# A change to a kernel

A Trainium2 kernel in raw Bass. Each change is traced through the code before it is run; then its result is given, and at the end why.

## The inputs

From the reference program:

~~~python
D_MODEL = 1024
BATCH = 1
SEQ = 512
DEPTH = 2
CHUNK = 64
N_A = max(1, DEPTH // 2)
N_B = DEPTH - N_A
GDN_HEADS = 8
GDN_HEAD_DIM = 128
GDN_WIDTH = GDN_HEADS * GDN_HEAD_DIM
CONV_WIDTH = 4
SB_HEADS = 16
SB_HEAD_DIM = 64
SB_WIDTH = SB_HEADS * SB_HEAD_DIM
Q_BLOCK = 128
EPS = 1e-6
DEPTH_2 = 1
HEAD_DIM = 64
MIX_WIDTH = D_MODEL
FOURIER_WIDTH = MIX_WIDTH // 2
ATTN_WIDTH = MIX_WIDTH - FOURIER_WIDTH
N_FOURIER_GROUPS = FOURIER_WIDTH // HEAD_DIM
N_SLOTS = ATTN_WIDTH // HEAD_DIM
DILATED_CONFIGS = ((128, 1), (512, 4), (2048, 16))
N_CFG = len(DILATED_CONFIGS)
N_ATTN_HEADS = N_SLOTS * N_CFG
QKV_WIDTH = N_ATTN_HEADS * HEAD_DIM
IN_WIDTH = 2 * FOURIER_WIDTH + 3 * QKV_WIDTH + ATTN_WIDTH
SPLIT_POINTS = tuple(int(p) for p in np.cumsum([FOURIER_WIDTH, FOURIER_WIDTH, QKV_WIDTH, QKV_WIDTH, QKV_WIDTH]))
NORM_EPS = 1e-6
MASK_VALUE = -1e30
_drawn_inputs = setup_inputs
def setup_inputs(seed=0):
    out = dict(first_inputs(seed))
    for name, value in second_inputs(seed + 1).items():
        if name != "x":
            out[name + "_2"] = value
    return out
def setup_inputs(seed=0):
    import zlib
    import numpy as np
    out = dict(_drawn_inputs(seed))
    spreads = {}
    factors = {'norm_g': 7.386,
     'b_ada': 2.792,
     'o_gain_a': 8.0,
     'kv_norm_g': 8.0,
     'b_ada_kv': 8.0,
     'k_gain': 8.0,
     'q_gain_b': 8.0,
     'norm_w_2': 6.51,
     'q_norm_w_2': 8.0,
     'k_norm_w_2': 8.0}
    for name, (base, spread) in spreads.items():
        noise = np.random.default_rng([zlib.crc32(name.encode()), seed]).standard_normal(out[name].shape)
        drawn = base * np.exp(spread * noise) if base else spread * noise
        out[name] = __import__('jax').numpy.asarray(drawn.astype(out[name].dtype))
    for name, factor in factors.items():
        out[name] = (out[name] * factor).astype(out[name].dtype)
    return out
~~~

## The kernel

This version passes the check below. Parts that the changes do not touch are left out, as marked.

~~~python
from contextlib import ExitStack
import numpy as np
import concourse.bass as bass
from concourse import mybir
F32 = mybir.dt.float32
F32R = mybir.dt.float32r
BF16 = mybir.dt.bfloat16
I32 = mybir.dt.int32
ALU = mybir.AluOpType
ACT = mybir.ActivationFunctionType
LN_EXP = "natural_log_exp_and_others"
T, D = 512, 1024
KD = D // 128
NT = T // 128
HG, CH = 8, 64
# ... lines 16 to 28 left out
def constants():
# ... lines 30 to 45 left out
    for n, b in enumerate(LEVELS):
        even = np.arange(CH)[(np.arange(CH) // b) % 2 == 0][None, :]
# ... lines 48 to 78 left out
def mixer_stack(nc, x, c, norm_g, w_ada, b_ada, w_in_a, conv_w_a, a_log_a, dt_bias_a, o_gain_a, w_out_a,
# ... lines 80 to 82 left out
    with ctx:
        def sb(name, shape, dt=F32, scope=None):
            return (scope or ctx).enter_context(nc.sbuf_tensor(name, shape, dt))
# ... lines 86 to 99 left out
        gt = sb("gt", [128, 16, 32])
# ... lines 101 to 103 left out
        def C(name):
            return cs[:, _C[name][0]:_C[name][1]]
        ident, ones, onesbd, tri = C("ident"), C("ones"), C("onesbd"), C("tri")
        epsc = C("eps")
        with ExitStack() as scope:
            whi = sb("whi", [128, 2, 2048], F32R, scope)
            wlo = sb("wlo", [128, 2, 2048], F32R, scope)
# ... lines 111 to 124 left out
                yst = sb("yst", [128, 2, 512], F32, s2)
            scan_scope = ExitStack()
            Sst = sb("Sst", [128, HG, 128], F32, scan_scope)
            Sgl = sb("Sgl", [128, HG, 128], F32, scan_scope)
            vnew = sb("vnew", [128, HG, 128], F32, scan_scope)
            osb = sb("osb", [128, HG, 128], F32, scan_scope)
            scan_scope.close()
# ... lines 132 to 141 stand in the diff
            with ExitStack() as s2:
                ada_a = sb("ada_a", [128, 4, 2048], F32, s2)
            with ExitStack() as s2:
                hA_hi = sb("hA_hi", [128, KD, T], F32R, s2)
                hA_lo = sb("hA_lo", [128, KD, T], F32R, s2)
            with ExitStack() as s2:
                xa = sb("xa", [128, HG, NT, 2, CH], F32, s2)
# ... lines 149 to 152 left out
            qkvT = sb("qkvT", [128, 24, T], F32, A)
# ... lines 154 to 164 left out
            V = sb("V", [128, NT, HG, 128], F32, A)
            ogain = sb("ogain", [128, 128], F32, A)
        with ExitStack() as B:
# ... lines 168 to 170 left out
            zsT = sb("zsT", [128, KD, T], F32, B)
            att_b = sb("att_b", [128, 2, 1280], F32, B)
            ybt = sb("ybt", [128, 2, 512], F32, B)
            after0 = sb("after0", [128, 384], F32, B)
            sb("pad_b", [128, KD * T - 3968], F32, B)
# ... lines 176 to 223 left out
        ps = ctx.enter_context(nc.psum_tensor("ps", [128, 8, 512], F32))
        dense = [ps[:, b, :] for b in range(4)]
        XT, attnT = xa[:, :, :, 0, :], xa[:, :, :, 1, :]
# ... lines 227 to 264 left out
        G_A, G_GDN, G_B, G_KB, G_QB, G_C, G_QA2, G_KA2, G_QB2, G_KB2 = 0, 1, 17, 18, 26, 34, 35, 39, 43, 51
# ... lines 266 to 278 left out
        conv_step, conv_done, silu_done, zs_done, qkn_done = (sem(n) for n in (
            "conv_step", "conv_done", "silu_done", "zs_done", "qkn_done"))
        gate_dve, gate_act, gate_pe, gz_done = (sem(n) for n in ("gate_dve", "gate_act", "gate_pe", "gz_done"))
        (v_tp, v_evac, k_tp, k_evac, g_bc, kkqk, eg_t, dm_done, dec_done, qd_done, attn_done, nt_done, xt1_done, xin_done,
         x_evac, yi_init, y_full, yi_done, xn_full, w_full, w_evac, dve_step) = (sem(n) for n in (
# ... lines 284 to 302 left out
        bat_done, rb_kept, kd_evac, xt_init = (sem(n) for n in ("bat_done", "rb_kept", "kd_evac", "xt_init"))
        gated_sums, sta_full, sta_done, yf_step = (sem(n) for n in ("gated_sums", "sta_full", "sta_done", "yf_step"))
        os_done, mc_done, rh_read = sem("os_done"), sem("mc_done"), sem("rh_read")
# ... lines 306 to 314 left out
        def v_stage(n):
            return (pT2 if n in (6, 7) else yst if n in (2, 3, 10, 11) else vst)[:, n % 2, :]
        def heads(ap):
            return ap.rearrange("p (i h) -> p i h", h=HG)
        def shares():
            return gt[:, 7:9, :].rearrange("p a b -> p (a b)")
        def out_bank(b, t):
# ... lines 322 to 327 stand in the diff
        def logits(n, j, at=0):
            return ps[:, 3 * (n % 2) + (0, 1, 2, 2)[j], (256 if j == 3 else 0) + at:(256 if j == 3 else 0) + 512 - 128 * j]
        def later_logits(n):
            return ps[:, 3 * (n % 2) + 1:3 * (n % 2) + 3, 0:384]
        def later_att(n):
            return att(n, 512).rearrange("p (b n) -> p b n", b=2)
        def even(ap, b):
            return ap.rearrange("p i (n two b) -> p i n two b", two=2, b=b)[:, :, :, 0, :]
        def odd(ap, b):
            return ap.rearrange("p i (n two b) -> p i n two b", two=2, b=b)[:, :, :, 1, :]
# ... lines 338 to 411 left out
        def _(pool):
# ... lines 413 to 418 left out
            with pool.Fori(1, 6) as i:
                for s in range(2):
                    pool.wait_ge(hi_ready, i * 2 + (s + 1))
                    pool.tensor_tensor(wlo[:, s, :], raw[:, s, :], whi[:, s, :].bitcast(F32),
                                       ALU.subtract).then_inc(lo_ready, 1)
            for d in (D_Z, D_Z + 1):
                for s in range(2):
# ... lines 426 to 432 stand in the diff
            pool.wait_ge(cz_done, 1)
            pool.wait_ge(cact_ready, 1)
            pool.tensor_copy(cactz[:, :, 23:24], cact[:, :].unsqueeze(2)).then_inc(cz_done, 1)
# ... lines 436 to 443 stand in the diff
                        pool.wait_ge(attn_done, h - 1)
# ... lines 445 to 464 stand in the diff
                z = zs[:, t, :].rearrange("p (h n) -> p h n", h=HG)
                pool.tensor_tensor(z, z, ogain[:, :].unsqueeze(1).broadcast_to([128, HG, 128]),
                                   ALU.mult).then_inc(gz_done, 1)
            pool.wait_ge(gate_act, 9)
            for j in range(1, 2 * NT):
                if j < 2 * NT - 1:
                    for g in range(2):
                        hs = slice(4 * g, 4 * g + 4)
                        pool.wait_ge(s_done, 2 * (j - 1) + g + 1)
                        decay = gt[:, 12 + j % 2, 8 * (j // 2) + 4 * g:8 * (j // 2) + 4 * g + 4]
                        pool.tensor_tensor(Sgl[:, hs, :], Sst[:, hs, :], decay.unsqueeze(2).broadcast_to([128, 4, 128]),
                                           ALU.mult).then_inc(sg_done, 1)
                if j % 2 == 0:
                    i = j // 2 - 1
                    for g in range(2):
                        hs = slice(4 * g, 4 * g + 4)
                        pool.wait_ge(os_done, 2 * i + g + 1)
                        pool.tensor_tensor(osb[:, hs, :], osb[:, hs, :],
                                           zs[:, i, 512 * g:512 * g + 512].rearrange("p (h n) -> p h n", h=4),
                                           ALU.mult).then_inc(y_done, 1)
# ... lines 485 to 487 left out
            for d in range(D_OUTB, len(blocks)):
                if d == D_OUT2 + 1:
# ... lines 490 to 494 left out
                    for grp, sums in ((0, qA), (1, qB)):
                        for hp in range(4):
# ... lines 497 to 500 left out
                            if grp:
                                pool.tensor_tensor(sums[:, hp, :].rearrange("p (r a) -> p r a", r=NCLS),
                                                   sums[:, hp, :].rearrange("p (r a) -> p r a", r=NCLS),
                                                   g.rearrange("p (a r) -> p r a", r=NCLS),
                                                   ALU.mult).then_inc(gated_sums, 1)
                            else:
                                pool.tensor_tensor(sums[:, hp, :], sums[:, hp, :], g, ALU.mult).then_inc(gated_sums, 1)
# ... lines 508 to 515 left out
        def _(act):
# ... lines 517 to 607 left out
            A(wba_hi[:, :, :], wba[:, :, :], ACT.Copy).then_inc(wba_split, 1)
# ... lines 609 to 614 left out
            def qkv_block(i):
                for s in range(2):
                    act.wait_ge(raw_loaded[s], (i + (load_of["dense", 0] + 2)) * 16)
                    act.wait_ge(dense_full, i * 4 + (2 * s + 2))
                    A(whi[:, s, :], raw[:, s, :], ACT.Copy).then_inc(hi_ready, 1)
# ... lines 620 to 632 left out
            def z_silu(b):
                for t in range(NT):
                    act.wait_ge(dense_full, 4 * (D_Z + b) + t + 1)
                    A(zs[64:128, t, 512 * b:512 * b + 512], dense[t][0:64, :], ACT.Silu)
                    A(zs[0:64, t, 512 * b:512 * b + 512], dense[t][64:128, :], ACT.Silu).then_inc(zs_done, 1)
# ... lines 638 to 643 left out
            act.wait_ge(gate_dve, 2)
            A(gt[:, 2, :], gt[:, 0, :], ACT.Abs).then_inc(gate_act, 1)
            A(gt[:, 3, :], gt[:, 1, :], ACT.Exp, scale=-1.0).then_inc(gate_act, 1)
            A(gt[:, 14, 0:8], alog[:, :], ACT.Exp).then_inc(gate_act, 1)
            act.wait_ge(gate_act, 1)
            A(gt[:, 2, :], gt[:, 2, :], ACT.Exp, scale=-1.0).then_inc(gate_act, 1)
            act.wait_ge(gate_act, 4)
            A(gt[:, 4, :], gt[:, 2, :], ACT.Ln, bias=1.0).then_inc(gate_act, 1)
# ... lines 652 to 658 left out
            act.wait_ge(gate_dve, 11)
            A(gt[:, 10, :], gt[:, 7, :], ACT.Exp).then_inc(gate_act, 1)
            A(gt[:, 11, :], gt[:, 8, :], ACT.Exp).then_inc(gate_act, 1)
            A(gt[:, 12, :], gt[:, 12, :], ACT.Exp).then_inc(gate_act, 1)
            A(gt[:, 13, :], gt[:, 13, :], ACT.Exp).then_inc(gate_act, 1)
            qk_root(8)
            qk_squares(12, 13)
            qk_root(10)
            qk_squares(14, 15)
            qk_root(12)
# ... lines 669 to 706 stand in the diff
                n = 2 * i + g
                act.wait_ge(o_full, n + 1)
                if i:
                    act.wait_ge(y_tp, n - 1)
                A(osb[:, 4 * g:4 * g + 4, :], ps[:, 4 + g, :].rearrange("p (h n) -> p h n", h=4),
                  ACT.Copy).then_inc(o_evac, 1)
# ... lines 713 to 722 left out
                A(oss[:, 0, g, 0:4], oss[:, 0, g, 0:4], ACT.Ln, scale=1.0 / 128, bias=epsc).then_inc(or_done, 1)
                act.wait_ge(or_done, 2 * n + 1)
                A(oss[:, 0, g, 0:4], oss[:, 0, g, 0:4], ACT.Exp, scale=-0.5).then_inc(or_done, 1)
            def scaled(i, g):
                act.wait_ge(or_done, 2 * (2 * i + g) + 2)
                for k in range(4):
                    last = A(osb[:, 4 * g + k, :], osb[:, 4 * g + k, :], ACT.Copy, scale=oss[:, 0, g, k:k + 1])
                last.then_inc(os_done, 1)
            def y_hi(i):
                for g in range(2):
                    n = 2 * i + g
                    act.wait_ge(y_tp, n + 1)
                    A(yA_hi[:, 4 * g:4 * g + 4, 128 * i:128 * i + 128],
                      ps[:, 6 + g, :].rearrange("p (h n) -> p h n", h=4), ACT.Copy).then_inc(yhi_done, 1)
            act.wait_ge(w_full, HG)
# ... lines 738 to 889 left out
            def window_exps(grp, keep, splits, beside=None, last=None):
                for n in range(16):
                    hp, t = divmod(n, 4)
                    for e in range(2):
# ... lines 894 to 897 left out
                        A(p2[:, n % 2, 256 * e:256 * e + 256], sc2[:, n % 2, 256 * e:256 * e + 256], ACT.Exp,
                          scale=-1.0, bias=nmx[:, grp, t, 2 * hp + e:2 * hp + e + 1],
# ... lines 900 to 969 left out
        def _(dve):
            STT, TT, copy = dve.scalar_tensor_tensor, dve.tensor_tensor, dve.tensor_copy
# ... lines 972 to 994 left out
            def norm(n0, r, mul, shift, hi, lo):
                def low(k):
                    dve.wait_ge(hhi_ready, n0 + k + 1)
                    dve.wait_ge(u_ready, n0 + k + 1)
                    if shift is None:
                        TT(lo[:, k, :], tmpu[:, k % 2, :], hi[:, k, :].bitcast(F32), ALU.subtract).then_inc(hlo_ready, 1)
                    else:
                        STT(lo[:, k, :], tmpu[:, k % 2, :], mods[:, shift + k:shift + k + 1],
                            hi[:, k, :].bitcast(F32), ALU.add, ALU.subtract).then_inc(hlo_ready, 1)
                for k in range(KD):
                    if n0 + k >= 2:
                        dve.wait_ge(hlo_ready, n0 + k - 1)
                    STT(tmpu[:, k % 2, :], xT[:, k, :], mul[:, k:k + 1], r,
                        ALU.mult, ALU.mult).then_inc(u_ready, 1)
# ... lines 1009 to 1014 left out
            def conv_tile(i, j):
# ... lines 1016 to 1019 left out
                dve.tensor_scalar(y, src, tap(3), None, ALU.mult).then_inc(conv_step, 1)
                for n in (1, 2):
                    dve.wait_ge(conv_step, i * 12 + (3 * j + n))
                    STT(y[:, n:], src[:, 0:T - n], tap(3 - n), y[:, n:], ALU.mult, ALU.add).then_inc(conv_step, 1)
                dve.wait_ge(conv_step, i * 12 + (3 * j + 3))
                STT(y[:, 3:], src[:, 0:T - 3], tap(0), y[:, 3:], ALU.mult, ALU.add).then_inc(conv_done, 1)
# ... lines 1026 to 1034 left out
            def lengths(t0, t1):
                for t in range(t0, t1):
                    dve.wait_ge(r_ready, G_GDN + t + 1)
                    STT(qkvT[:, t, :], qkvT[:, t, :], 128.0 ** -0.5 if t < HG else 1.0, rbuf[:, (G_GDN + t) % 2, :],
                        ALU.mult, ALU.mult).then_inc(qkn_done, 1)
# ... lines 1040 to 1044 left out
            TT(heads(gt[:, 0, :]), ba[:, :, 8:16], dtb[:, :].unsqueeze(1).broadcast_to([128, NT, HG]),
               ALU.add).then_inc(gate_dve, 1)
            copy(heads(gt[:, 1, :]), ba[:, :, 0:8]).then_inc(gate_dve, 1)
            dve.wait_ge(gate_act, 5)
            STT(gt[:, 15, :], gt[:, 0, :], 0.0, gt[:, 4, :], ALU.max, ALU.add).then_inc(gate_dve, 1)
            dve.wait_ge(gate_dve, 3)
            STT(heads(gt[:, 5, :]), heads(gt[:, 15, :]), -1.0, gt[:, 14, 0:8].unsqueeze(1).broadcast_to([128, NT, HG]),
                ALU.mult, ALU.mult).then_inc(gate_dve, 1)
            dve.tensor_scalar(gt[:, 3, :], gt[:, 3, :], 1.0, None, ALU.add).then_inc(gate_dve, 1)
            dve.wait_ge(gate_dve, 5)
            dve.reciprocal(gt[:, 6, :], gt[:, 3, :]).then_inc(gate_dve, 1)
            dve.wait_ge(gate_dve, 6)
            dve.tensor_scalar(gt[:, 9, :], gt[:, 6, :], -1.0, None, ALU.mult).then_inc(gate_dve, 1)
            lengths(4, 8)
            dve.wait_ge(gate_pe, 4)
            copy(gt[:, 7, :], baps[:, 64:96]).then_inc(gate_dve, 1)
            dve.wait_ge(gate_dve, 8)
            TT(gt[:, 8, :], baps[:, 96:128], gt[:, 7, :], ALU.subtract).then_inc(gate_dve, 1)
# ... lines 1063 to 1114 stand in the diff
            TT(mods[:, 16:64].rearrange("p (u m) -> p m u", m=2), modps[:, 16:64].rearrange("p (m u) -> p m u", m=2),
               cols1[:, 40:88].rearrange("p (u m) -> p m u", m=2), ALU.add).then_inc(mods_ready, 1)
            dve.wait_ge(mods_ready, 3)
            STT(amul[:, 1, :], mods[:, 56:64], 1.0, cols1[:, 88:96], ALU.add, ALU.mult).then_inc(mods_ready, 1)
            STT(amul[:, 2, :], mods[:, 32:40], 1.0, cols1[:, 16:24], ALU.add, ALU.mult).then_inc(mods_ready, 1)
            def gated(i):
                for g in range(2):
# ... lines 1122 to 1124 left out
                    for k in range(4):
                        h = 4 * g + k
                        m = STT(osb[:, h, :], osb[:, h, :], nmx[:, 0, g, k:k + 1], zs[:, i, 128 * h:128 * h + 128],
                                ALU.mult, ALU.mult)
                    m.then_inc(y_done, 1)
            def y_low(i):
                for g in range(2):
                    n = 2 * i + g
                    dve.wait_ge(yhi_done, n + 1)
                    ys = (slice(None), slice(4 * g, 4 * g + 4), slice(128 * i, 128 * i + 128))
                    TT(yA_lo[ys], ps[:, 6 + g, :].rearrange("p (h n) -> p h n", h=4), yA_hi[ys].bitcast(F32),
                       ALU.subtract).then_inc(ylo_done, 1)
            dve.wait_ge(w_evac, HG)
            for j in range(2 * NT):
                i, c = divmod(j, 2)
                rows64 = slice(64 * c, 64 * c + 64)
                for g in range(2):
                    hs = slice(4 * g, 4 * g + 4)
                    dve.wait_ge(vn_full, 2 * j + g + 1)
                    TT(vnew[rows64, hs, :], ps[rows64, g, :].rearrange("p (h n) -> p h n", h=4),
                       gt[rows64, 6, 8 * i + 4 * g:8 * i + 4 * g + 4].unsqueeze(2).broadcast_to([64, 4, 128]),
                       ALU.mult).then_inc(vn_done, 1)
                if j < 2 * NT - 1:
                    for g in range(2):
# ... lines 1149 to 1153 left out
                        else:
                            dve.wait_ge(sg_done, 2 * (j - 1) + g + 1)
                            TT(Sst[:, hs, :], su, Sgl[:, hs, :], ALU.add).then_inc(s_done, 1)
# ... lines 1157 to 1162 left out
            def residual(d, n, gate):
                for j in range(4):
                    m = (n + j) % 8
                    dve.wait_ge(dense_full, 4 * d + j + 1)
                    STT(xT[:, m, :], dense[j], mods[:, gate + m:gate + m + 1], xT[:, m, :],
                        ALU.mult, ALU.add).then_inc(res_done, 1)
# ... lines 1169 to 1172 left out
            dve.wait_ge(r_ready, G_B + 1)
            copy(rB, rbuf[:, G_B % 2, :]).then_inc(rb_kept, 1)
# ... lines 1175 to 1244 left out
            for cc in range(2):
                for two in range(2):
                    half = slice(64 * two, 64 * two + 64)
# ... lines 1248 to 1382 left out
        def _(pe):
# ... lines 1384 to 1433 left out
            def products_t(s, t, h):
                hi, lo = unit(whi, s, "t"), unit(wlo, s, "t")
                ts = slice(128 * t, 128 * t + 128)
# ... lines 1437 to 1518 left out
            def head_sums(n, g):
                pe.wait_ge(sq_ready, n + 2)
                pe.wait_ge(ss_read, g)
# ... lines 1522 to 1532 left out
            pe.transpose(ps[:, 4, 0:104], rows[0:104, 0, :], ident[0:104, 0:104]).then_inc(cols_full, 1)
            pe.transpose(ps[:, 5, 0:122], rows[0:122, 1, :], ident[0:122, 0:122]).then_inc(cols_full, 1)
# ... lines 1535 to 1559 left out
            def gdn_sums(*tiles):
# ... lines 1561 to 1564 left out
                if tiles[0] >= 4:
                    pe.wait_ge(ss_read, g - 2)
# ... lines 1567 to 1577 left out
            for i in range(NT):
                last = pe.transpose(baps[:, 16 * i:16 * i + 16], bat[:, 128 * i:128 * i + 128], ident[0:16, 0:16])
            last.then_inc(ba_full, 1)
            dense_unit(D_Z, 1, hA, lambda t: gdn_sums(*((4, 5), (6, 7), ())[t]))
            pe.wait_ge(gate_dve, 4)
            for n, m in enumerate((tri, onesbd, C("half0"), C("half1"))):
                mm(baps[:, 64 + 32 * n:96 + 32 * n], m, gt[:, 5, :], start=True, stop=True).then_inc(gate_pe, 1)
# ... lines 1585 to 1674 stand in the diff
            late_columns()
            pe.wait_ge(x_evac, 18 * (HG // 2))
            pe.wait_ge(w_evac, HG)
            pe.wait_ge(qd_done, HG)
            pe.wait_ge(attn_done, HG)
            pe.wait_ge(mods_ready, 3)
            def y_transposes(i):
                for g in range(2):
# ... lines 1683 to 1686 left out
                    for k in range(4):
                        last = pe.transpose(ps[:, 6 + g, 128 * k:128 * k + 128], osb[:, 4 * g + k, :], C("swap"))
                    last.then_inc(y_tp, 1)
            for j in range(2 * NT):
                i, c = divmod(j, 2)
                rs, other = slice(64 * c, 64 * c + 64), slice(64 - 64 * c, 128 - 64 * c)
                cs128 = slice(128 * i + 64 * c, 128 * i + 64 * c + 64)
                for g in range(2):
                    if c == 0:
                        if i:
                            pe.wait_ge(vn_done, 2 * (j - 1) + g + 1)
                        for k in range(4):
                            h = 4 * g + k
                            for cc in range(2):
                                half = slice(64 * cc, 64 * cc + 64)
                                last = mm(ps[half, g, 128 * k:128 * k + 128], XT[half, h, i, :], V[half, i, h, :],
# ... lines 1703 to 1759 left out
            def qk(n):
                s, kt = n % 2, n // 2
                rs, other = slice(64 * s, 64 * s + 64), slice(64 - 64 * s, 128 - 64 * s)
# ... lines 1763 to 1793 left out
            def weighted(kt):
# ... lines 1795 to 1797 left out
                for j in range(NT):
                    for n in (2 * kt, 2 * kt + 1):
                        rs = slice(64 * (n % 2), 64 * (n % 2) + 64)
# ... lines 1801 to 1849 left out
            def window(grp, beside):
                pe.wait_ge(kqn_done, 24 + 16 * grp)
                def scores(n):
                    hp, t = divmod(n, 4)
                    ts = slice(128 * t, 128 * t + 128)
                    for e in range(2):
                        rs, bank = slice(64 * e, 64 * e + 64), ps[:, 4 + e, :]
# ... lines 1857 to 2038 left out
~~~

## The check

Each version is built for the chip and then run in the instruction-level simulator with its race detector on. The run must end, and the outputs must be finite and agree with the reference within bounds. A version can fail by a data race, a semaphore race, a deadlock, NaN or inf, wrong values, a read of memory that it has not written, or a refusal by the build. The simulator fills memory that was never written with NaN and refuses most reads of bytes that still belong to an earlier tile. The race detector takes semaphore waits and drains, with what follows from them, as order. Queue order serves between TensorE's matmuls and transposes, except in the row-tile case below; on another engine it does not order a compute instruction's write after an earlier compute instruction's read, whatever the distance. It also counts as data races, when nothing orders them, two engines on one PSUM bank and 32-partition quadrant, reads included; two matmuls from different row tiles of one tiling mode into one bank and quadrant; and two Pool instructions in which different Q7 cores both read or both write the same 16 partitions, the cores being counted from each operand's start partition. A wait on an engine's compute instruction covers its earlier compute instructions. Most reads of SBUF or PSUM bytes last written under another tensor's name are refused, padding included.

## Change 1, to the kernel above

~~~diff
--- before.py
+++ after.py
@@ -132,10 +132,10 @@
         with ExitStack() as scope:
             egt = sb("egt", [128, 2, 512], F32, scope)
             dec = sb("dec", [128, 2, 4, CH], F32, scope)
-            ntm = sb("ntm", [128, 2, 4, CH], F32, scope)
-            xin = sb("xin", [128, 2, 4, CH], F32, scope)
+            ntm = sb("ntm", [128, 4, 4, CH], F32, scope)
+            xin = sb("xin", [128, 4, 4, CH], F32, scope)
             yib = sb("yib", [128, 2, 2, 4, CH], F32, scope)
-            kbg = sb("kbg", [128, 2, 4, 128], F32, scope)
+            kbg = sb("kbg", [128, 4, 4, 128], F32, scope)
         hold = sb("hold", [128, 12288])
         assert hold is not None
         with ExitStack() as A:
@@ -322,6 +322,15 @@
             return ps[:, t if b == 0 else (4, 6, 0, 1)[t], :]
         def tiles64(ap):
             return ap[:, 0:256].rearrange("p (i n) -> p i n", i=NT)
+        def half_bank(bank, s):
+            return ps[:, bank, 256 * s:256 * s + 256].rearrange("p (i n) -> p i n", i=NT)
+        Y_BANK, X_BANK, XT_BANK, W_BANK = 0, 1, 2, 6
+        def v_bank(h):
+            return 1 if h == 1 else 4
+        def k_bank(h):
+            return 2 if h == 1 else 5
+        def g_bank(h):
+            return 0 if h == 0 else 3
         off = {0: 0, 1: 512, 2: 896, 3: 1152}
         def att(n, at=0, end=1280):
             return att_a[:, n % 5, at:end] if n % 5 < 3 else att_b[:, n % 5 - 3, at:end]
@@ -426,7 +435,7 @@
                     split_lo(d, s)
             identb = C("id64").unsqueeze(1).broadcast_to([128, NT, CH])
             def restore(p, lv, s):
-                pool.tensor_copy(yib[:, s, lv % 2, :, :], identb).then_inc(yi_init, 1)
+                pool.tensor_copy(yib[:, s, (p + lv) % 2, :, :], identb).then_inc(yi_init, 1)
             pool.wait_ge(cst_loaded, 16)
             pool.wait_ge(hlo_ready, KD)
             pool.memset(cactz[:, :, :], 0.0).then_inc(cz_done, 1)
@@ -436,8 +445,7 @@
             pool.wait_ge(dense_full, 4 * D_OUTA)
             for h in range(HG):
                 pool.tensor_copy(XT[:, h, :, :], identb).then_inc(xt_init, 1)
-            pool.wait_ge(gate_dve, 8)
-            for p in range(HG // 2):
+            def masked_sums(p):
                 for s in range(2):
                     h = 2 * p + s
                     if p:
@@ -445,20 +453,31 @@
                     pool.tensor_tensor(dec[:, s, :, :], C("decmask").unsqueeze(1).broadcast_to([128, NT, CH]),
                                        heads(gt[:, 7, :])[:, :, h].unsqueeze(2).broadcast_to([128, NT, CH]),
                                        ALU.subtract).then_inc(mc_done, 1)
-                for lv in range(2):
-                    for s in range(2):
-                        if p:
-                            pool.wait_ge(xn_full, 10 * (p - 1) + 2 * (4 - lv) + s + 1)
-                        restore(p, lv, s)
+            def decayed_queries(p):
                 for s in range(2):
                     h = 2 * p + s
                     pool.wait_ge(eg_t, h + 1)
                     pool.wait_ge(kkqk, h + 1)
                     pool.tensor_tensor(qkvT[:, h, :], qkvT[:, h, :], egt[:, s, :], ALU.mult).then_inc(qd_done, 1)
-                for lv in range(2, 5):
+            def restores(p, levels):
+                for lv in levels:
                     for s in range(2):
-                        pool.wait_ge(xn_full, 10 * p + 2 * (lv - 2) + s + 1)
+                        if lv >= 2:
+                            pool.wait_ge(xn_full, 10 * p + 2 * (lv - 2) + s + 1)
+                        elif p:
+                            pool.wait_ge(xn_full, 10 * (p - 1) + 2 * (lv + 3) + s + 1)
                         restore(p, lv, s)
+            pool.wait_ge(gate_dve, 8)
+            masked_sums(0)
+            restores(0, (0, 1))
+            decayed_queries(0)
+            for p in range(HG // 2):
+                if p < HG // 2 - 1:
+                    masked_sums(p + 1)
+                restores(p, (2, 3, 4))
+                if p < HG // 2 - 1:
+                    decayed_queries(p + 1)
+                    restores(p + 1, (0, 1))
             pool.wait_ge(zs_done, 8)
             pool.wait_ge(small_loaded, 64)
             for t in range(NT):
@@ -669,38 +688,47 @@
             qk_root(14)
             z_silu(1)
             nc.scalar.preload_act_table_set(LN_EXP)
+            def head_rows(h):
+                act.wait_ge(v_tp, h + 1)
+                A(V[:, :, h, :], ps[:, v_bank(h), :].rearrange("p (i n) -> p i n", i=4), ACT.Copy).then_inc(v_evac, 1)
+                act.wait_ge(k_evac, h + 1)
+                for i in range(NT):
+                    k = A(qkvT[:, 16 + h, 128 * i:128 * i + 128], ps[:, k_bank(h), 128 * i:128 * i + 128], ACT.Copy,
+                          scale=gt[:, 11, 8 * i + h:8 * i + h + 1])
+                k.then_inc(kd_evac, 1)
+                act.wait_ge(g_bc, h + 1)
+                if h >= 2:
+                    act.wait_ge(qd_done, h - 1)
+                A(egt[:, h % 2, :], ps[:, g_bank(h), :], ACT.Exp).then_inc(eg_t, 1)
+            def head_decays(h):
+                act.wait_ge(dm_done, h + 1)
+                A(dec[:, h % 2, :, :], dec[:, h % 2, :, :], ACT.Exp).then_inc(dec_done, 1)
+            head_rows(0)
+            head_rows(1)
+            head_decays(0)
+            head_decays(1)
             for p in range(HG // 2):
-                for s in range(2):
-                    h = 2 * p + s
-                    act.wait_ge(v_tp, h + 1)
-                    A(V[:, :, h, :], ps[:, 3 * s, :].rearrange("p (i n) -> p i n", i=4), ACT.Copy).then_inc(v_evac, 1)
-                    act.wait_ge(k_evac, h + 1)
-                    for i in range(NT):
-                        k = A(qkvT[:, 16 + h, 128 * i:128 * i + 128], ps[:, 3 * s + 1, 128 * i:128 * i + 128], ACT.Copy,
-                              scale=gt[:, 11, 8 * i + h:8 * i + h + 1])
-                    k.then_inc(kd_evac, 1)
-                    act.wait_ge(g_bc, h + 1)
-                    if p:
-                        act.wait_ge(qd_done, h - 1)
-                    A(egt[:, s, :], ps[:, 3 * s + 2, :], ACT.Exp).then_inc(eg_t, 1)
-                for s in range(2):
-                    h = 2 * p + s
-                    act.wait_ge(dm_done, h + 1)
-                    A(dec[:, s, :, :], dec[:, s, :, :], ACT.Exp).then_inc(dec_done, 1)
                 for lv, b in enumerate(LEVELS):
                     for s in range(2):
                         h = 2 * p + s
                         act.wait_ge(xn_full, 10 * p + 2 * lv + s + 1)
                         if lv < 4:
-                            A(even(xin[:, s, :, :], b), even(tiles64(ps[:, 3 * s + 2, :]), b),
-                              ACT.Copy).then_inc(x_evac, 1)
-                        A(odd(XT[:, h, :, :], b), odd(tiles64(ps[:, 3 * s, :]), b), ACT.Copy).then_inc(x_evac, 1)
+                            A(even(xin[:, h % 4, :, :], b), even(half_bank(X_BANK, s), b), ACT.Copy).then_inc(x_evac, 1)
+                        A(odd(XT[:, h, :, :], b), odd(half_bank(XT_BANK, s), b), ACT.Copy).then_inc(x_evac, 1)
+                    if p < HG // 2 - 1:
+                        if lv == 0:
+                            head_rows(2 * p + 2)
+                        elif lv == 1:
+                            head_rows(2 * p + 3)
+                            head_decays(2 * p + 2)
+                        elif lv == 2:
+                            head_decays(2 * p + 3)
                 for s in range(2):
                     h = 2 * p + s
                     act.wait_ge(w_full, h + 1)
-                    for half, bank in enumerate((6, 3 * s + 2)):
+                    for half, bank in enumerate((W_BANK, X_BANK)):
                         last = A(qkvT[:, 8 + h, :].rearrange("p (i c n) -> p i c n", c=2, n=CH)[:, :, half, :],
-                                 tiles64(ps[:, bank, :]), ACT.Copy, scale=-1.0)
+                                 half_bank(bank, s), ACT.Copy, scale=-1.0)
                     last.then_inc(w_evac, 1)
             junk, oss = arow, nmx
             def o_stats(i, g):
@@ -1063,52 +1091,72 @@
             copy(gt[:, 12, :], baps[:, 128:160]).then_inc(gate_dve, 1)
             copy(gt[:, 13, :], baps[:, 160:192]).then_inc(gate_dve, 1)
             lengths(8, 16)
+            def keys_scaled(h):
+                dve.wait_ge(k_tp, h + 1)
+                if h >= 4:
+                    dve.wait_ge(w_full, h - 3)
+                TT(kbg[:, h % 4, :, :], ps[:, k_bank(h), :].rearrange("p (i n) -> p i n", i=NT),
+                   heads(gt[:, 10, :])[:, :, h].unsqueeze(2).broadcast_to([128, NT, 128]),
+                   ALU.mult).then_inc(k_evac, 1)
+            def decay_exponents(h):
+                dve.wait_ge(eg_t, h + 1)
+                dve.wait_ge(mc_done, h + 1)
+                for c in range(2):
+                    rs = slice(64 * c, 64 * c + 64)
+                    m = TT(dec[rs, h % 2, :, :],
+                           ps[rs, g_bank(h), :].rearrange("p (i c n) -> p i c n", c=2, n=CH)[:, :, c, :],
+                           dec[rs, h % 2, :, :], ALU.add)
+                m.then_inc(dm_done, 1)
+            def first_inverse(h):
+                dve.wait_ge(dec_done, h + 1)
+                dve.wait_ge(kkqk, h + 1)
+                dve.wait_ge(gate_dve, 7)
+                if h >= 4:
+                    dve.wait_ge(y_full, 10 * (h // 2 - 1))
+                for i in range(NT):
+                    m = STT(ntm[:, h % 4, i, :], half_bank(4, h % 2)[:, i, :],
+                            gt[:, 9, 8 * i + h:8 * i + h + 1], dec[:, h % 2, i, :], ALU.mult, ALU.mult)
+                m.then_inc(nt_done, 1)
+                dve.wait_ge(nt_done, h + 1)
+                dve.wait_ge(xt_init, h + 1)
+                dve.copy_predicated(XT[:, h, :, :], C("m1t").bitcast(I32).unsqueeze(1).broadcast_to([128, NT, CH]),
+                                    ntm[:, h % 4, :, :]).then_inc(xt1_done, 1)
+            def scores_decayed(h):
+                TT(attnT[:, h, :, :], half_bank(5, h % 2), dec[:, h % 2, :, :], ALU.mult).then_inc(attn_done, 1)
+                dve.wait_ge(xt1_done, h + 1)
+                dve.transpose(xin[:, h % 4, :, :], XT[:, h, :, :]).then_inc(xin_done, 1)
             dve.wait_ge(gate_act, 9)
+            for h in range(2):
+                keys_scaled(h)
+            for h in range(2):
+                decay_exponents(h)
+            for h in range(2):
+                first_inverse(h)
+                scores_decayed(h)
             for p in range(HG // 2):
-                for s in range(2):
-                    h = 2 * p + s
-                    dve.wait_ge(k_tp, h + 1)
-                    if h >= 2:
-                        dve.wait_ge(w_full, h - 1)
-                    TT(kbg[:, s, :, :], ps[:, 3 * s + 1, :].rearrange("p (i n) -> p i n", i=NT),
-                       heads(gt[:, 10, :])[:, :, h].unsqueeze(2).broadcast_to([128, NT, 128]),
-                       ALU.mult).then_inc(k_evac, 1)
-                for s in range(2):
-                    h = 2 * p + s
-                    dve.wait_ge(eg_t, h + 1)
-                    dve.wait_ge(mc_done, h + 1)
-                    for c in range(2):
-                        rs = slice(64 * c, 64 * c + 64)
-                        m = TT(dec[rs, s, :, :],
-                               ps[rs, 3 * s + 2, :].rearrange("p (i c n) -> p i c n", c=2, n=CH)[:, :, c, :],
-                               dec[rs, s, :, :], ALU.add)
-                    m.then_inc(dm_done, 1)
-                for s in range(2):
-                    h = 2 * p + s
-                    dve.wait_ge(dec_done, h + 1)
-                    dve.wait_ge(kkqk, h + 1)
-                    dve.wait_ge(gate_dve, 7)
-                    for i in range(NT):
-                        m = STT(ntm[:, s, i, :], ps[:, 3 * s, CH * i:CH * i + CH],
-                                gt[:, 9, 8 * i + h:8 * i + h + 1], dec[:, s, i, :], ALU.mult, ALU.mult)
-                    m.then_inc(nt_done, 1)
-                    dve.wait_ge(nt_done, h + 1)
-                    dve.wait_ge(xt_init, h + 1)
-                    dve.copy_predicated(XT[:, h, :, :], C("m1t").bitcast(I32).unsqueeze(1).broadcast_to([128, NT, CH]),
-                                        ntm[:, s, :, :]).then_inc(xt1_done, 1)
-                    TT(attnT[:, h, :, :], tiles64(ps[:, 3 * s + 1, :]), dec[:, s, :, :],
-                       ALU.mult).then_inc(attn_done, 1)
-                    dve.wait_ge(xt1_done, h + 1)
-                    dve.transpose(xin[:, s, :, :], XT[:, h, :, :]).then_inc(xin_done, 1)
                 for lv, b in enumerate(LEVELS):
                     mask = C("lev")[:, 32 * lv:32 * lv + 32].bitcast(I32).rearrange("p (n b) -> p n b", b=b)
                     for s in range(2):
                         dve.wait_ge(y_full, 10 * p + 2 * lv + s + 1)
                         dve.wait_ge(yi_init, 10 * p + 2 * lv + s + 1)
                         dve.copy_predicated(
-                            even(yib[:, s, lv % 2, :, :], b),
+                            even(yib[:, s, (p + lv) % 2, :, :], b),
                             mask.unsqueeze(1).broadcast_to([128, NT, 32 // b, b]),
-                            even(tiles64(ps[:, 3 * s + 1, :]), b)).then_inc(yi_done, 1)
+                            even(half_bank(Y_BANK, s), b)).then_inc(yi_done, 1)
+                    if p < HG // 2 - 1:
+                        if lv == 0:
+                            keys_scaled(2 * p + 2)
+                        elif lv == 1:
+                            decay_exponents(2 * p + 2)
+                            keys_scaled(2 * p + 3)
+                        elif lv == 2:
+                            decay_exponents(2 * p + 3)
+                            first_inverse(2 * p + 2)
+                        elif lv == 3:
+                            scores_decayed(2 * p + 2)
+                            first_inverse(2 * p + 3)
+                        else:
+                            scores_decayed(2 * p + 3)
             dve.wait_ge(ada_done, 32)
             copy(arow[:, 0, :], modrow(2 * EARLY)).then_inc(row_done, 1)
             dve.wait_ge(mod_full, 2 * EARLY + 1)
@@ -1585,90 +1633,133 @@
             dense_unit(D_Z + 1, 0, hA, lambda t: gdn_sums(*((), (8, 9), (10, 11))[t]))
             dense_unit(D_Z + 1, 1, hA, lambda t: gdn_sums(*((12, 13), (14, 15), ())[t]))
             TILES = [(i, c) for i in range(NT) for c in range(2)]
-            def block64(bank, i, c):
-                return ps[64 * c:64 * c + 64, bank, CH * i:CH * i + CH]
+            def block64(bank, s, i, c):
+                return ps[64 * c:64 * c + 64, bank, 256 * s + CH * i:256 * s + CH * i + CH]
             fill = [(a, s) for a in range(4, 16) for s in range(2)]
             def filler():
                 if fill:
                     late_unit(*fill.pop(0))
+            def head_turned(h):
+                if h == 0:
+                    pe.wait_ge(ss_read, G_B)
+                elif h == 1:
+                    pe.wait_ge(zs_done, 7)
+                elif h % 2:
+                    pe.wait_ge(v_evac, h)
+                elif h == 2:
+                    pe.wait_ge(nt_done, 2)
+                    pe.wait_ge(v_evac, 1)
+                else:
+                    pe.wait_ge(nt_done, h)
+                for i in range(NT):
+                    last = pe.transpose(ps[:, v_bank(h), 128 * i:128 * i + 128], qkvT[:, 16 + h, 128 * i:128 * i + 128], ident)
+                last.then_inc(v_tp, 1)
+                pe.wait_ge(qkn_done, HG + h + 1)
+                if h >= 2:
+                    if h % 2:
+                        pe.wait_ge(k_evac, h)
+                        pe.wait_ge(kd_evac, h)
+                    else:
+                        pe.wait_ge(attn_done, h)
+                for i in range(NT):
+                    last = pe.transpose(ps[:, k_bank(h), 128 * i:128 * i + 128], qkvT[:, 8 + h, 128 * i:128 * i + 128], ident)
+                last.then_inc(k_tp, 1)
+            def head_gates(h):
+                if h == 0:
+                    pe.wait_ge(zs_done, 5)
+                elif h == 1:
+                    pe.wait_ge(zs_done, 8)
+                elif h >= 2:
+                    pe.wait_ge(eg_t, h)
+                    pe.wait_ge(dm_done, h)
+                for i in range(NT):
+                    last = mm(ps[:, g_bank(h), 128 * i:128 * i + 128],
+                              gt[:, 5, 8 * i + h:8 * i + h + 1].broadcast_to([128, 128]), tri, start=True, stop=True)
+                last.then_inc(g_bc, 1)
+            def keys_keys(h):
+                if h % 2 == 0:
+                    pe.wait_ge(v_evac, 1 if h == 0 else h + 2)
+                for i, c in TILES:
+                    ts = slice(128 * i + 64 * c, 128 * i + 64 * c + 64)
+                    mm(block64(4, h % 2, i, c), qkvT[:, 8 + h, ts], qkvT[:, 8 + h, ts], start=True, stop=True)
+            def keys_queries(h):
+                if h % 2 == 0:
+                    pe.wait_ge(k_evac, h + 2)
+                    pe.wait_ge(kd_evac, h + 2)
+                for i, c in TILES:
+                    ts = slice(128 * i + 64 * c, 128 * i + 64 * c + 64)
+                    last = mm(block64(5, h % 2, i, c), qkvT[:, 8 + h, ts], qkvT[:, h, ts], start=True, stop=True)
+                last.then_inc(kkqk, 1)
+            for h in range(2):
+                head_turned(h)
+                head_gates(h)
+            for h in range(2):
+                keys_keys(h)
+            for h in range(2):
+                keys_queries(h)
+            filler()
             for p in range(HG // 2):
-                for s in range(2):
-                    h = 2 * p + s
-                    A, B, Cb = (ps[:, 3 * s + n, :] for n in range(3))
-                    if p == 0:
-                        pe.wait_ge(zs_done, 8 if s else 5)
-                        pe.wait_ge(ss_read, G_B)
-                    else:
-                        pe.wait_ge(x_evac, 18 * p)
-                    for i in range(NT):
-                        last = pe.transpose(A[:, 128 * i:128 * i + 128], qkvT[:, 16 + h, 128 * i:128 * i + 128], ident)
-                    last.then_inc(v_tp, 1)
-                    pe.wait_ge(qkn_done, HG + h + 1)
-                    if h == 0:
-                        pe.wait_ge(zs_done, 6)
-                    for i in range(NT):
-                        last = pe.transpose(B[:, 128 * i:128 * i + 128], qkvT[:, 8 + h, 128 * i:128 * i + 128], ident)
-                    last.then_inc(k_tp, 1)
-                    if h == 0:
-                        pe.wait_ge(zs_done, 7)
-                    if p:
-                        pe.wait_ge(w_evac, h - 1)
-                    for i in range(NT):
-                        last = mm(Cb[:, 128 * i:128 * i + 128],
-                                  gt[:, 5, 8 * i + h:8 * i + h + 1].broadcast_to([128, 128]), tri, start=True, stop=True)
-                    last.then_inc(g_bc, 1)
-                for s in range(2):
-                    h = 2 * p + s
-                    pe.wait_ge(v_evac, h + 1)
-                    for i, c in TILES:
-                        ts = slice(128 * i + 64 * c, 128 * i + 64 * c + 64)
-                        mm(block64(3 * s, i, c), qkvT[:, 8 + h, ts], qkvT[:, 8 + h, ts], start=True, stop=True)
-                    pe.wait_ge(k_evac, h + 1)
-                    pe.wait_ge(kd_evac, h + 1)
-                    for i, c in TILES:
-                        ts = slice(128 * i + 64 * c, 128 * i + 64 * c + 64)
-                        last = mm(block64(3 * s + 1, i, c), qkvT[:, 8 + h, ts], qkvT[:, h, ts], start=True, stop=True)
-                    last.then_inc(kkqk, 1)
-                filler()
+                nxt = 2 * p + 2 if p < HG // 2 - 1 else None
                 for lv, b in enumerate(LEVELS):
                     for s in range(2):
                         h = 2 * p + s
                         if lv == 0:
-                            pe.wait_ge(attn_done, h + 1)
+                            if h == 0:
+                                pe.wait_ge(eg_t, 1)
+                                pe.wait_ge(dm_done, 1)
                             pe.wait_ge(xin_done, h + 1)
                         else:
-                            pe.wait_ge(x_evac, 18 * p + 4 * (lv - 1) + 2 * s + 2)
+                            pe.wait_ge(x_evac, 18 * p + 4 * (lv - 1) + 2 * s + 1)
                         for i, c in TILES:
                             rs = slice(64 * c, 64 * c + 64)
-                            last = mm(block64(3 * s + 1, i, c), ntm[rs, s, i, :], xin[rs, s, i, :],
+                            last = mm(block64(Y_BANK, s, i, c), ntm[rs, h % 4, i, :], xin[rs, h % 4, i, :],
                                       start=True, stop=True)
                         last.then_inc(y_full, 1)
+                    if nxt is not None:
+                        if lv < 2:
+                            head_turned(nxt + lv)
+                        elif lv == 2:
+                            keys_keys(nxt)
+                            keys_keys(nxt + 1)
                     filler()
+                    if nxt is not None:
+                        if lv < 2:
+                            head_gates(nxt + lv)
+                        elif lv == 2:
+                            keys_queries(nxt)
+                            keys_queries(nxt + 1)
                     for s in range(2):
                         h = 2 * p + s
                         n = 10 * p + 2 * lv + s + 1
                         pe.wait_ge(yi_done, n)
                         if lv == 0:
-                            pe.wait_ge(nt_done, h + 1)
+                            pe.wait_ge(xt1_done, h + 1)
+                            if p:
+                                pe.wait_ge(w_evac, 2 * p)
+                            else:
+                                pe.wait_ge(v_evac, 2)
+                                pe.wait_ge(k_evac, 2)
+                                pe.wait_ge(kd_evac, 2)
+                        else:
+                            pe.wait_ge(x_evac, 18 * p + 4 * (lv - 1) + 2 * s + 2)
                         for i, c in TILES:
                             rs = slice(64 * c, 64 * c + 64)
                             if lv < 4:
-                                mm(block64(3 * s + 2, i, c), XT[rs, h, i, :], yib[rs, s, lv % 2, i, :],
+                                mm(block64(X_BANK, s, i, c), XT[rs, h, i, :], yib[rs, s, (p + lv) % 2, i, :],
                                    start=True, stop=True)
-                            last = mm(block64(3 * s, i, c), yib[rs, s, lv % 2, i, :], XT[rs, h, i, :],
+                            last = mm(block64(XT_BANK, s, i, c), yib[rs, s, (p + lv) % 2, i, :], XT[rs, h, i, :],
                                       start=True, stop=True)
                         last.then_inc(xn_full, 1)
+                filler()
                 for s in range(2):
                     h = 2 * p + s
                     pe.wait_ge(x_evac, 18 * p + 16 + s + 1)
-                    if h:
-                        pe.wait_ge(w_evac, h)
-                    else:
+                    if h == 0:
                         pe.wait_ge(gate_dve, 11)
                     for i, c in TILES:
                         rs = slice(64 * c, 64 * c + 64)
-                        last = mm(ps[:, (6, 3 * s + 2)[c], CH * i:CH * i + CH], kbg[rs, s, i, :], XT[rs, h, i, :],
-                                  start=True, stop=True)
+                        last = mm(ps[:, (W_BANK, X_BANK)[c], 256 * s + CH * i:256 * s + CH * i + CH],
+                                  kbg[rs, h % 4, i, :], XT[rs, h, i, :], start=True, stop=True)
                     last.then_inc(w_full, 1)
             while fill:
                 filler()
~~~

### Trace

1. The hunks in order.
 - Allocation: `ntm`, `xin` and `kbg` go from 2 to 4 slots.
 - Helpers: `half_bank`, `Y_BANK, X_BANK, XT_BANK, W_BANK = 0, 1, 2, 6`, and `v_bank`, `k_bank`, `g_bank`. The two heads of a pair now share a bank, columns 0-255 and 256-511, where they had banks 0-2 and 3-5.
 - Pool: `restore` uses slot `(p + lv) % 2`. The pair loop is split into `masked_sums`, `restores` and `decayed_queries`, run one pair ahead except the `restores` of levels 2 to 4.
 - ACT: `head_rows` and `head_decays` for the next pair are interleaved after levels 0-2. The x and w evacuations read half banks.
 - DVE: `keys_scaled`, `decay_exponents`, `first_inverse` and `scores_decayed` for the next pair are interleaved with the levels.
 - PE: `head_turned`, `head_gates`, `keys_keys` and `keys_queries` are interleaved. `block64` takes `s`. The per-head `w_evac` wait before the w products is gone, replaced by `w_evac, 2 * p` at level 0.

2. Space. The scope was egt 4 + dec 2 + ntm 2 + xin 2 + yib 4 + kbg 4 = 18 KiB per partition, and is now 4 + 2 + 4 + 4 + 4 + 8 = 26 KiB. `hold` after it is 12288 × 4 = 48 KiB from the same base, so the peak does not grow. The layout overlays `whi` (16 KiB) and now 10 KiB of `wlo`. Could a write land while the dense products still read `wlo`? Pool starts after `dense_full, 4 * D_OUTA`, and DVE's kbg write waits for `k_tp`, which PE posts after its dense units. Those lines close it. The refill of `whi` and `wlo` for the output block stands in omitted lines.

3. First writers. `kbg[:, h % 4]`, `ntm[:, h % 4]`, `xin[:, h % 4]` and each `yib` slot are written whole before they are read. Slot reuse: kbg at h=4 waits for `w_full, 1`, and ntm at h=4 waits for `y_full, 10`, the last Y of pair 0. For yib at p=1, lv=0 the slot is 1, last read at p=0, lv=3; the wait is `xn_full` 7 + s, which matches those products. These hold.

4. Is there a cycle?
 - Prologue: PE needs `zs_done` 5, 7, 8 and `ss_read`. ACT runs `head_rows(0)` and `(1)` after `k_evac` 1 and 2. DVE's `decay_exponents(0)` needs `eg_t` 1 and `mc_done` 1 from `masked_sums(0)`. `kkqk` 1 follows `k_evac` 2 and `kd_evac` 2.
 - p=0, lv=0: `head_turned(2)` needs `nt_done` 2 and `attn_done` 2, both from the prologue. `head_gates(2)` needs `eg_t` 2 and `dm_done` 2, also there.
 - p=0, lv=1: `head_turned(3)` needs `v_evac` 3, `k_evac` 3 and `kd_evac` 3, from `head_rows(2)` after ACT's level 0. `head_gates(3)` needs `dm_done` 3, which DVE posts after the level 1 copies.
 - p=0, lv=2: `keys_keys(2)` needs `v_evac` 4, from `head_rows(3)` after ACT's level 1. DVE's `first_inverse(2)` needs `kkqk` 3, posted before PE's level 2 X products.
 - Pool at p=0: `masked_sums(1)` needs `attn_done` 1 and 2, and `decayed_queries(1)` needs `eg_t` 4 and `kkqk` 4.
 - The last pair skips the interleaving.
 No cycle appears in the printed lines.

5. `Y_BANK` = 0 at p=0, lv=0. PE issues for s=0 eight products into bank 0, columns 0-255, ending with `y_full` 1. For s=1 its only wait is `pe.wait_ge(xin_done, h + 1)`, that is 2, and then it writes columns 256-511 of the same bank. DVE posts `xin_done` 2 in `scores_decayed(1)`, ahead of its level loop. DVE's s=0 copy waits for `y_full, 1` and `yi_init, 1` and reads `half_bank(Y_BANK, 0)`. What orders that read with PE's s=1 write? PE's next wait on `yi_done` comes only after both Y groups. The read is released by `y_full` 1, before the s=1 products must be finished, and no semaphore goes either way. Both touch all four quadrants of bank 0.

6. Do disjoint columns help? The Trainium skill's PSUM page says that a TensorE write and a VectorE or ScalarE access to one bank and 32-partition quadrant collide even at different columns, and that the rule is to guard by bank × quadrant. The check counts such a pair as a data race. So step 5 ends in a finding.

7. The X and XT banks. For s=0 PE fills banks 1 and 2 and posts `xn_full` 1. For s=1 it waits for `yi_done` 2, which comes from DVE, and for `xt1_done` 2 at level 0, or `x_evac` of its own level-before count afterwards. ACT waits for `xn_full` 1 and reads `half_bank(X_BANK, 0)` and `half_bank(XT_BANK, 0)`. PE's s=1 products into banks 1 and 2 do not wait for those reads. It is the same fault on ACT.

8. The W bank. At p=0, s=0 waits for `x_evac` 17 and `gate_dve` 11 and posts `w_full` 1; s=1 waits for `x_evac` 18 and writes banks 6 and 1. ACT posts `x_evac` 18 before it waits for `w_full` 1, so its read of banks 6 and 1 for head 0 runs beside PE's head 1 products. The removed line `pe.wait_ge(w_evac, h)` had ordered bank 6 here.

9. Bank 5 in the prologue. `keys_queries(0)` posts `kkqk` 1, and `keys_queries(1)` follows with no wait into columns 256-511. DVE's `first_inverse(0)` needs only `kkqk` 1 and `dec_done` 1, and then `scores_decayed(0)` reads `half_bank(5, 0)`. Nothing waits for `kkqk` 2. This is the earliest unordered pair, though DVE's preceding STT instructions and copy may in practice put time between. Bank 4 does not have this fault within the prologue: both `keys_keys` calls precede `kkqk` 1 on PE, and a wait on an engine's compute instruction covers its earlier compute instructions.

10. Other bank handovers. Bank 0 from g to Y waits for `eg_t` 1 and `dm_done` 1. Bank 3 at h=2 waits for `eg_t` 2 and `dm_done` 2. Bank 4 at h=2 waits for `nt_done` 2, and bank 5 for `attn_done` 2. ACT and DVE take turns on bank 5 through `act.wait_ge(k_evac, h + 1)`, and on g through `dve.wait_ge(eg_t, h + 1)`. These handovers are ordered. The bank that `late_unit` uses is in omitted lines.

11. Operands. Half-bank outputs are 64 fp32 columns inside one bank, the GpSimd instructions use SBUF only, and the DVE instructions take at most one PSUM tensor. No build refusal is visible.

12. Weighing. The faults of steps 5, 7, 8 and 9 all come from the two heads of a pair sharing a bank while the first head's half is read on the first head's count. They are missing orders, so they hold on any schedule, and each level repeats them. No deadlock, NaN source or stale read was found ahead of them. The forecast is a data race by PSUM bank conflict: bank 5 or bank 0 between TensorE and VectorE in the first pair, then banks 1, 2 and 6 with ScalarE.

Verdict before the run: it fails with a data race (chance of passing: 4 in 100).

### Result

The version failed with a data race.

~~~text
PsumBankConflict: PSUM bank conflict (core 0): DVE READ(ps) and the earlier PE WRITE(ps) both use PSUM bank 5, partitions 0-31, and nothing orders them: the earlier instruction is PE instruction #993 and engine DVE is only synchronized with PE instructions through #986.
Prior Instruction I-5014 :  PE Matmult out=[dt.float32@ps_set+3008:[[4096, 64], [1, 64]]] in=[dt.float32@qkvT_set+896:[[12288, 128], [1, 64]], dt.float32@qkvT_set+4992:[[12288, 128], [1, 64]]] start_tensor_calc=True stop_tensor_calc=True tile_size=(128, 64) tile_position=(0, 0) 
Current Instruction I-2881 : DVE TensorTensor out=[dt.float32@xa_set+64:[[4096, 128], [128, 4], [1, 64]]] in=[dt.float32@ps_set+2560:[[4096, 128], [1, 256]], dt.float32@dec_set:[[512, 128], [1, 256]]] op=AluOpType.mult  update:S[attn_done]++1
~~~

## Trying a fix

Step 9 found it. Offset 3008 is bank 5, column 448: head 1's `keys_queries`, PE #993. DVE's bank 5 read at 2560 is head 0's `attnT` product, ordered only through #986, the end of `kkqk` 1. Steps 5, 7 and 8 need the same pairwise handover.

~~~diff
--- before.py
+++ after.py
@@ -712,5 +712,5 @@
                     for s in range(2):
                         h = 2 * p + s
-                        act.wait_ge(xn_full, 10 * p + 2 * lv + s + 1)
+                        act.wait_ge(xn_full, 10 * p + 2 * lv + 2)
                         if lv < 4:
                             A(even(xin[:, h % 4, :, :], b), even(half_bank(X_BANK, s), b), ACT.Copy).then_inc(x_evac, 1)
@@ -726,5 +726,5 @@
                 for s in range(2):
                     h = 2 * p + s
-                    act.wait_ge(w_full, h + 1)
+                    act.wait_ge(w_full, 2 * p + 2)
                     for half, bank in enumerate((W_BANK, X_BANK)):
                         last = A(qkvT[:, 8 + h, :].rearrange("p (i c n) -> p i c n", c=2, n=CH)[:, :, half, :],
@@ -1110,5 +1110,5 @@
             def first_inverse(h):
                 dve.wait_ge(dec_done, h + 1)
-                dve.wait_ge(kkqk, h + 1)
+                dve.wait_ge(kkqk, 2 * (h // 2) + 2)
                 dve.wait_ge(gate_dve, 7)
                 if h >= 4:
@@ -1138,5 +1138,5 @@
                     mask = C("lev")[:, 32 * lv:32 * lv + 32].bitcast(I32).rearrange("p (n b) -> p n b", b=b)
                     for s in range(2):
-                        dve.wait_ge(y_full, 10 * p + 2 * lv + s + 1)
+                        dve.wait_ge(y_full, 10 * p + 2 * lv + 2)
                         dve.wait_ge(yi_init, 10 * p + 2 * lv + s + 1)
                         dve.copy_predicated(
@@ -1742,5 +1742,5 @@
                                 pe.wait_ge(kd_evac, 2)
                         else:
-                            pe.wait_ge(x_evac, 18 * p + 4 * (lv - 1) + 2 * s + 2)
+                            pe.wait_ge(x_evac, 18 * p + 4 * lv)
                         for i, c in TILES:
                             rs = slice(64 * c, 64 * c + 64)
~~~

Each reader now waits until both heads have filled the shared bank, and X products wait for both heads' evacuations of the preceding level, 18p + 4lv. Y writes already follow both `yi_done` counts, and W writes follow `w_evac` 2p. The later counts that the readers wait for come from PE work that needs none of the reads held for that count, and `x_evac` 18p + 4lv comes from ACT's reads of the preceding level, so no cycle appears. No space is added. The remaining risk is the banks of `late_unit` and the overlay reuse in omitted lines. Chance of passing: 83 in 100.

The patched version passed the check.

The run confirms that the ordered handovers build and satisfy the check without a deadlock; the patched version was not run on a chip. The patch cures the fault by real semaphore order and keeps the shared banks. It gives up overlap of one head's reads with the other's products. It also holds the bank 4 read of `first_inverse(0)` for the second head, more than that bank needs. The Y, X/XT and w hunks were not tested alone.

## Why change 1 failed

The rule is in the message and in the Trainium skill's PSUM page: two engines on one bank and quadrant collide even at disjoint columns, and reads can return wrong data. In the earlier passing kernel each head had its own bank, `3 * s + 1`, so a head's own count sufficed. A chip would be harmed whenever the two overlap in time; four STTs and a copy come first on DVE, and no run shows whether the two overlap.

The trace in hindsight. The forecast was right. Step 9 decided it and names the reported pair as earliest.

False words:
- Step 4, `k_evac` 3 "from `head_rows(2)`": DVE's `keys_scaled(2)` posts it after the level 0 copies, and `head_rows(2)` only waits for it. The finding of no cycle stands.
- Step 9, "Nothing waits for `kkqk` 2": `first_inverse(1)` and Pool's `decayed_queries(0)` wait for 2. Nothing on DVE does so before head 0's read.
- Step 9, "needs only `kkqk` 1 and `dec_done` 1": `gate_dve` 7, `nt_done` 1 and `xt_init` 1 are waited for too. None covers the head 1 products.
- Step 12, "each level repeats them": true of Y and X/XT, but the w products come once a pair. The bank 5 fault is confined to the prologue: `scores_decayed(2 * p + 2)` follows level 3's `y_full`, issued after `keys_queries`.

The faults of steps 5, 7 and 8 were never reported by a run; the patched version orders all three. Steps 2 and 10 leave the refill and `late_unit` to omitted lines.

To carry over. When a change puts two heads' PSUM results in one bank, check that every TensorE write into that bank and quadrant is ordered either before or after each read of it by another engine, whichever columns they touch. A write that comes first must be covered by the reader's wait, for which its own columns' count may not be enough; a write that comes later must wait for the readers of both halves.
